# A change to a kernel

A Trainium2 kernel in raw Bass. Each change is traced through the code before it is run; then its result is given, and at the end why.

## The inputs

From the reference program:

~~~python
D_MODEL = 1024
BATCH = 1
SEQ = 512
DEPTH = 1
RMS_EPS = 1e-6
HG_HEADS = 4
HG_DK = 128
HG_DV = 128
HG_WIDTH = 512
HG_CHUNK = 64
RW_HEADS = 8
RW_HEAD = 64
RW_WIDTH = 512
RW_DECAY_LORA = 64
RW_AAA_LORA = 64
RW_GATE_LORA = 128
RW_GN_EPS = 64e-5
RW_COLS = 1792
IN_WIDTHS = (512, 512, 512, 512, 1792, 1024, 1024)
IN_COLS = 5888
PK_HEADS = 8
PK_DIM = 128
PK_HALF = 64
N_KEYS = 128
N_EXPERTS = 16384
PK_TOPK = 16
PEER_BLOCK = 128
PLE_DIM = 256
kernel_name = "hgrn2_rwkv7_peer_hybrid_block"
_drawn_inputs = setup_inputs
def setup_inputs(seed: int = 0) -> dict:
    key = jax.random.key(seed)
    ks = jax.random.split(key, 32)
    f32 = jnp.float32
    def nrm(k, shape, scale):
        return jax.random.normal(k, shape, f32) * scale
    def gain(k, shape):
        return 1.0 + 0.02 * jax.random.normal(k, shape, f32)
    return {
        "x": nrm(ks[0], (BATCH, SEQ, D_MODEL), 1.0),
        "p": nrm(ks[1], (DEPTH, BATCH, SEQ, PLE_DIM), 1.0),
        "norm_mix_w": gain(ks[2], (DEPTH, D_MODEL)),
        "w_in": nrm(ks[3], (DEPTH, D_MODEL, IN_COLS), D_MODEL ** -0.5),
        "hg_lb": nrm(ks[4], (DEPTH + 1, HG_WIDTH), 0.1),
        "hg_norm_w": gain(ks[5], (DEPTH, HG_WIDTH)),
        "rw_mu": jax.random.uniform(ks[6], (DEPTH, RW_COLS), f32),
        "rw_w0": jax.random.uniform(ks[7], (DEPTH, RW_WIDTH), f32, minval=-5.5, maxval=-0.5),
        "rw_w2": nrm(ks[8], (DEPTH, RW_DECAY_LORA, RW_WIDTH), 0.1),
        "rw_a0": nrm(ks[9], (DEPTH, RW_WIDTH), 0.1),
        "rw_a2": nrm(ks[10], (DEPTH, RW_AAA_LORA, RW_WIDTH), 0.1),
        "rw_g2": nrm(ks[11], (DEPTH, RW_GATE_LORA, RW_WIDTH), RW_GATE_LORA ** -0.5),
        "rw_k_k": 0.85 + nrm(ks[12], (DEPTH, RW_WIDTH), 0.02),
        "rw_k_a": gain(ks[13], (DEPTH, RW_WIDTH)),
        "rw_r_k": nrm(ks[14], (DEPTH, RW_WIDTH), 0.1),
        "rw_ln_w": gain(ks[15], (DEPTH, RW_WIDTH)),
        "rw_ln_b": nrm(ks[16], (DEPTH, RW_WIDTH), 0.02),
        "w_branch_hg": nrm(ks[17], (DEPTH, HG_WIDTH, D_MODEL), HG_WIDTH ** -0.5),
        "w_branch_rw": nrm(ks[18], (DEPTH, RW_WIDTH, D_MODEL), RW_WIDTH ** -0.5),
        "w_out": nrm(ks[19], (DEPTH, D_MODEL, D_MODEL), D_MODEL ** -0.5),
        "norm_ffn_w": gain(ks[20], (DEPTH, D_MODEL)),
        "peer_wq": nrm(ks[21], (DEPTH, D_MODEL, PK_HEADS * PK_DIM), D_MODEL ** -0.5),
        "peer_keys": nrm(ks[22], (DEPTH, 2, N_KEYS, PK_HALF), PK_HALF ** -0.5),
        "peer_u": nrm(ks[23], (DEPTH, N_EXPERTS, D_MODEL), D_MODEL ** -0.5),
        "peer_v": nrm(ks[24], (DEPTH, N_EXPERTS, D_MODEL), PK_HEADS ** -0.5),
        "norm_ple_w": gain(ks[25], (DEPTH, D_MODEL)),
        "ple_proj": nrm(ks[26], (DEPTH, PLE_DIM, D_MODEL), PLE_DIM ** -0.5),
        "ple_gate": nrm(ks[27], (DEPTH, D_MODEL, D_MODEL), D_MODEL ** -0.5),
        "final_norm_w": gain(ks[28], (D_MODEL,)),
    }
def setup_inputs(seed=0):
    import zlib
    import numpy as np
    out = dict(_drawn_inputs(seed))
    spreads = {}
    factors = {'hg_lb': 5.641,
     'hg_norm_w': 43.839,
     'rw_w2': 2.951,
     'rw_a0': 2.946,
     'rw_k_k': 126.347,
     'rw_k_a': 4.35,
     'rw_ln_w': 50.81,
     'rw_ln_b': 54.07,
     'norm_ple_w': 200.0,
     'final_norm_w': 20.478,
     'norm_ffn_w': 16.422}
    for name, (base, spread) in spreads.items():
        noise = np.random.default_rng([zlib.crc32(name.encode()), seed]).standard_normal(out[name].shape)
        drawn = base * np.exp(spread * noise) if base else spread * noise
        out[name] = __import__('jax').numpy.asarray(drawn.astype(out[name].dtype))
    for name, factor in factors.items():
        out[name] = (out[name] * factor).astype(out[name].dtype)
    return out
~~~

## The kernel

This version passes the check below. Parts that the changes do not touch are left out, as marked.

~~~python
from contextlib import ExitStack
import concourse.bass as bass
from concourse import mybir
F32 = mybir.dt.float32
I32 = mybir.dt.int32
U32 = mybir.dt.uint32
ALU = mybir.AluOpType
ACT = mybir.ActivationFunctionType
AX = mybir.AxisListType
P = 128
SEQ = 512
D = 1024
KD = D // P
NB = SEQ // P
EPS = 1e-6
GN_EPS = 64e-5
HG_HEADS = 4
RW_HEADS = 8
PAIRS = RW_HEADS // 2
RH = 64
LEVELS = [64, 32, 16, 8, 4, 2, 1]
STRIP = 256
RING = 3
PK_HEADS = 8
N_KEYS = 128
TOPK = 16
PLE = 256
CAND = [TOPK // (i + 1) for i in range(TOPK)]
N_CAND = sum(CAND)
EXP_HALF = 0.6065306597126334
# ... lines 31 to 36 stand in the diff
for _name, _n in [("norm_mix", 8), ("mu", 14), ("w0", 4), ("a0", 4), ("k_k", 4), ("k_a", 4), ("r_k", 4),
                  ("ln_w", 4), ("ln_b", 4), ("lb0", 4), ("lb1", 4), ("hg_norm", 4), ("norm_ple", 8)]:
    COLS[_name] = (_at, _n)
    _at += _n
N_COLS = _at
RW_STRIPS = [14, 10, 11, 8, 9, 12, 13]
FEATURE_STRIPS = RW_STRIPS + [0, 1, 2, 3, 6, 7]
TOKEN_STRIPS = [4, 5]
GATE_STRIPS = list(range(15, 23))
class Link:
    def __init__(self, eng, sem):
        self.eng, self.sem, self.n = eng, sem, 0
    def __call__(self, ins):
        ins.then_inc(self.sem, 1)
        self.n += 1
        self.eng.wait_ge(self.sem, self.n)
    def restart(self):
        self.eng.sem_clear(self.sem)
        self.n = 0
class Core:
    def __init__(self, nc, ctx):
        self.nc, self.phase_sems = nc, []
        self.const = ctx.enter_context(nc.sbuf_tensor("const", [P, 3072], F32))
        self.arena = ctx.enter_context(nc.sbuf_tensor("arena", [P, 97 * SLOT], F32))
        self.bank = [ctx.enter_context(nc.psum_tensor(f"bank{i}", [P, 512], F32)) for i in range(8)]
        at = 0
        def const(n):
            nonlocal at
            at += n
            return self.const[:, at - n:at]
        self.ident = const(P)
        self.ones_pair = const(P)
        self.ones_full = const(P)
        self.mask_t = const(len(LEVELS) * P).rearrange("p (l t) -> p l t", t=P)
        self.mask_n = const(len(LEVELS) * P).rearrange("p (l t) -> p l t", t=P)
        self.causal = const(2 * P).rearrange("p (a t) -> p a t", a=2)
        self.masks = self.const[:, 0:at]
        self.cols = const(N_COLS)
        self.lb = const(4)
        self.one_minus_lb = const(4)
        self.one_minus_ka = const(4)
        self.iota_cand = const(N_CAND)
        self.stats = const(64)
        self.zero_col = const(1)
    def sem(self, name):
        self.phase_sems.append(self.nc.alloc_semaphore(name=name))
        return self.phase_sems[-1]
    def end_phase(self):
# ... lines 85 to 99 left out
def make_constants(core, gp, made):
# ... lines 101 to 107 left out
    did(gp.affine_select(out=core.ident, in_=core.ident, pattern=[[-1, P]], compare_op=ALU.not_equal, fill=1.0,
# ... lines 109 to 119 left out
        for mask, half, lo in ((core.mask_t, 1, 0), (core.mask_n, 0, n_)):
# ... lines 121 to 126 left out
    did(gp.iota(core.iota_cand, pattern=[[1, N_CAND]], base=0, channel_multiplier=0,
                allow_small_or_imprecise_dtypes=True))
    assert n == N_CONSTANTS
def project(core, x, w_in_strips, params, w2, a2, g2):
    nc = core.nc
    m = mixer_inputs(core)
    bank = core.bank
# ... lines 134 to 186 left out
    with nc.Block() as block:
# ... lines 188 to 202 left out
        def _(pe):
# ... lines 204 to 206 left out
            for dk in range(KD):
                for b in range(NB):
                    if dk >= 2 and b == 0:
                        pe.wait_ge(h_ready, dk - 1)
                    ins = pe.transpose(bank[6 + dk % 2][:, b * P:(b + 1) * P], xs[:, b, dk * P:(dk + 1) * P], core.ident)
                ins.then_inc(turned, 1)
            pe.wait_ge(h_ready, KD)
            def strips(i, count):
                for s in range(count):
                    pe.wait_ge(strip_loaded[s], 16 * (i + 1))
                    for half in range(2):
                        tile = 2 * s + half
                        if not (isinstance(i, int) and i == 0):
# ... lines 220 to 256 left out
        def _(act):
# ... lines 258 to 264 left out
            for b in (0, 2):
                act.activation(xs[:, b, :], x_in[:, b, :], ACT.Copy, scale=rstd[:, b:b + 1]).then_inc(scaled_a, 1)
            act.wait_ge(loaded_p, 48)
            for dk in range(KD):
                act.wait_ge(turned, dk + 1)
                act.activation(m["h_t"][:, dk, :], bank[6 + dk % 2][:], ACT.Copy,
# ... lines 271 to 274 left out
            def take_rw(t):
# ... lines 276 to 278 left out
                act.activation(raw[t % 2][:, 1:SEQ + 1], bank[t % 6][:], ACT.Copy).then_inc(cols_taken, 1)
# ... lines 280 to 305 left out
            for j in range(12):
# ... lines 307 to 313 left out
                if not 4 <= j < 8:
                    dest = m["hq"][:, j, :] if j < 4 else m["hgo"][:, j - 8, :]
                    ins = act.activation(dest, bank[t % 6][:], ACT.Copy)
# ... lines 317 to 319 left out
            for t in range(n_feature, n_feature + 2 * NB):
                act.wait_ge(cols_ready, t + 1)
                s, b = divmod(t - n_feature, NB)
                act.activation(m["vh"][:, b, s * STRIP:(s + 1) * STRIP], bank[t % 6][:, 0:STRIP],
                               ACT.Copy).then_inc(cols_taken, 1)
        @block.vector
        def _(v):
# ... lines 327 to 337 left out
            v.tensor_scalar(mean, ssq, 1.0 / D, EPS, ALU.mult, ALU.add).then_inc(ms_ready, 1)
# ... lines 339 to 352 left out
            link(v.tensor_tensor(top, lb_t[:, 2, :], lb_t[:, 3, :], ALU.add))
            link(v.reciprocal(lb_t[:, 0, :], top))
            link(v.tensor_tensor(core.lb, lb_t[:, 2, :], lb_t[:, 0, :], ALU.mult))
            v.tensor_scalar(core.one_minus_lb, core.lb, -1.0, 1.0, ALU.mult, ALU.add)
            at, n = COLS["k_a"]
            link(v.tensor_scalar(core.one_minus_ka, core.cols[:, at:at + n], -1.0, 1.0, ALU.mult, ALU.add))
            def mix_shift(t):
# ... lines 360 to 362 left out
                v.scalar_tensor_tensor(out=dest, in0=diff[:, 0, :], scalar=core.col("mu", c),
                                       in1=raw[t % 2][:, 1:SEQ + 1], op0=ALU.mult, op1=ALU.add).then_inc(mixed, 1)
# ... lines 365 to 372 left out
            for j in range(PAIRS):
# ... lines 374 to 376 left out
                v.tensor_tensor_scan(m["cum"][:, j, :], chunk_ones, m["ld"][:, j, :], 0.0, ALU.mult, ALU.add)
            def finish_kk(j):
                a, k, kk = m["nb"][:, j, :], m["k"][:, j, :], m["kk"][:, j, :]
                v.wait_ge(lora_taken, 2 * j + 2)
                link(v.tensor_scalar(ka[:, 0, :], a, core.col("k_a", j), core.one_minus_ka[:, j:j + 1], ALU.mult, ALU.add))
# ... lines 382 to 391 left out
            for j in range(12):
# ... lines 393 to 399 left out
                elif j < 8:
                    h = j - 4
                    v.tensor_scalar(m["hcum"][:, h, :], sig[:, j % 2, :], core.one_minus_lb[:, h:h + 1],
                                    core.lb[:, h:h + 1], ALU.mult, ALU.add).then_inc(hg_used, 1)
                    v.wait_ge(hg_used, j + 1)
                    v.tensor_scalar(m["hk"][:, h, :], m["hcum"][:, h, :], -1.0, 1.0, ALU.mult,
                                    ALU.add).then_inc(f_ready, 1)
# ... lines 407 to 411 left out
            for h in range(HG_HEADS):
                ins = v.tensor_tensor_scan(m["hcum"][:, h, :], chunk_ones, ln_f[:, h, :], 0.0, ALU.mult, ALU.add)
            link(ins)
def mix(core):
    nc = core.nc
    m = mixer_inputs(core)
    bank = core.bank
# ... lines 419 to 461 left out
    with nc.Block() as block:
# ... lines 463 to 468 left out
        def _(act):
            act.wait_ge(first_state, 1)
            act.nop().then_inc(act_end, 1)
            with act.Fori(0, NB) as c:
# ... lines 473 to 476 left out
                act.activation(v_stage, m["v"][:, :, now], ACT.Copy).then_inc(s["staged"], 1)
                act.activation(v_h, m["vh"][:, bass.ds(c, 1), :], ACT.Copy)
                act.activation(k_stage, m["hk"][:, :, now], ACT.Copy).then_inc(s["staged"], 1)
# ... lines 480 to 488 left out
                act.activation(v_tok, heads_of(bank[6]), ACT.Copy).then_inc(s["tok_taken"], 1)
# ... lines 490 to 494 left out
                act.activation(k_tok, heads_of(bank[7]), ACT.Copy).then_inc(s["tok_taken"], 1)
                act.wait_ge(s["tok_ready"], after("tok_ready", c, 3))
                act.activation(b_tok, heads_of(bank[6]), ACT.Copy).then_inc(s["tok_taken"], 1)
                level_exp(2)
                act.wait_ge(s["tok_ready"], after("tok_ready", c, 4))
                act.activation(k_tok_h, heads_of(bank[7]), ACT.Copy).then_inc(s["tok_taken"], 1)
                for b in range(2):
                    act.wait_ge(s["x_first"], after("x_first", c, b + 1))
                    act.activation(x_n[:, 4 * b:4 * b + 4, :], heads_of(bank[head_bank["z"][b]]),
                                   ACT.Copy).then_inc(s["x_first_taken"], 1)
                for i in range(n_inv):
                    for b in range(2):
                        act.wait_ge(inv_y[b], c * n_inv + i + 1)
                        act.activation(y_sb[:, b], heads_of(bank[head_bank["y"][b]]),
                                       ACT.Copy).then_inc(inv_y_taken[b], 1)
# ... lines 510 to 512 left out
                for e in range(2):
                    ins = act.activation(rhs[:, 4 * e:4 * e + 4, :],
                                         bank[(2, 5)[e]][:, 0:PAIRS * RH].rearrange("p (j v) -> p j v", v=RH), ACT.Copy)
                ins.then_inc(s["rhs_taken"], 1)
                act.wait_ge(s["u_ready"], after("u_ready", c, 1))
                act.activation(u, bank[3][:].rearrange("p (h v) -> p h v", v=RH), ACT.Copy).then_inc(s["u_taken"], 1)
                act.wait_ge(s["hg_out"], after("hg_out", c, 1))
                act.activation(m["hq"][:, :, now], heads_of(bank[0]), ACT.Copy)
                act.wait_ge(s["out_ready"], after("out_ready", c, 1))
                act.activation(m["ld"][:, :, now], heads_of(bank[4]), ACT.Copy).then_inc(act_end, 1)
        @block.vector
        def _(v):
            link = Link(v, vector_link)
            v.wait_ge(first_state, 1)
            v.nop().then_inc(dve_end, 1)
            with v.Fori(0, NB) as c:
# ... lines 529 to 570 left out
                for j in range(PAIRS):
# ... lines 572 to 578 left out
                    if j == 0:
                        v.wait_ge(s["hg_scores"], after("hg_scores", c, 1))
                        v.tensor_tensor(att_t, heads_of(bank[0]), core.ident.unsqueeze(1).to_broadcast([P, HG_HEADS, P]),
                                        ALU.mult).then_inc(s["hg_att"], 1)
                    if j % 2 == 1:
# ... lines 584 to 587 left out
                        v.tensor_tensor(x_t[:, heads, :], x_t[:, heads, :],
                                        core.ident.unsqueeze(1).to_broadcast([P, 4, P]), ALU.add).then_inc(s["xt_first"], 1)
# ... lines 590 to 607 left out
                for h in range(HG_HEADS):
                    v.scalar_tensor_tensor(out=state_h[:, h, :], in0=state_h[:, h, :], scalar=e_inter[:, h, P - 1:P],
                                           in1=heads_of(bank[1])[:, h, :], op0=ALU.mult, op1=ALU.add)
                v.wait_ge(s["state_ready"], after("state_ready", c, 1))
                link(v.tensor_tensor(state, state_0, bank[6][:, 0:PAIRS * RH].rearrange("p (j v) -> p j v", v=RH), ALU.add))
# ... lines 613 to 615 left out
        def _(pe):
            pe.wait_ge(first_state, 1)
            pe.nop().then_inc(pe_end, 1)
            with pe.Fori(0, NB) as c:
# ... lines 620 to 623 left out
                def turn(src, to):
                    for j in range(4):
                        ins = pe.transpose(bank[to][:, j * P:(j + 1) * P], src[:, j, :], core.ident)
# ... lines 627 to 658 left out
                for b in range(2):
# ... lines 660 to 662 left out
                    for j in range(4):
                        ins = pe.transpose(bank[head_bank["z"][b]][:, j * P:(j + 1) * P], x_t[:, 4 * b + j, :], core.ident)
# ... lines 665 to 734 left out
                pe.nop().then_inc(pe_end, 1)
def finish(core, x, w_in_strips, g2, w_branch_hg, w_branch_rw, w_out, norm_ffn, wq):
    nc = core.nc
    m = mixer_inputs(core)
    bank = core.bank
# ... lines 740 to 748 left out
    x2 = core.slots(41, 8, D)[:, X2_AT[0], :]
# ... lines 750 to 787 left out
    with nc.Block() as block:
        @block.sync
        def _(sp):
# ... lines 791 to 804 left out
            sp.dma_start(x2, x[0:P, :]).then_inc(x_loaded, 16)
# ... lines 806 to 808 left out
        def _(pe):
# ... lines 810 to 853 left out
            for half in range(2):
                for k in range(4):
                    dk = 4 * half + k
                    ins = pe.transpose(bank[6 + half][:, k * P:(k + 1) * P], h_tok[:, dk * P:(dk + 1) * P], core.ident)
# ... lines 858 to 871 left out
        def _(act):
            act.wait_ge(g2_loaded, 16)
            act.nop().then_inc(gates_taken, 4)
            with act.Fori(0, PAIRS) as j:
                one = bass.ds(j, 1)
                act.wait_ge(y_done, j + 1)
                act.activation(g2_now, g2_all[:, bass.ds(j * P, P)], ACT.Copy).then_inc(g2_staged, 1)
# ... lines 879 to 893 left out
            act.activation(junk, x2, ACT.Square, accum_out=ssq).then_inc(squares, 1)
            act.wait_ge(ms_ready, 1)
            act.activation(root, mean, ACT.Sqrt).then_inc(x2_rooted, 1)
            for half in range(2):
                act.wait_ge(turned, half + 1)
                act.activation(h_t[:, 4 * half:4 * half + 4, :], bank[6 + half][:].rearrange("p (k t) -> p k t", t=P),
                               ACT.Copy).then_inc(turned_taken, 1)
            for h in range(PK_HEADS):
                act.wait_ge(q_ready, h + 1)
                act.activation(q_t[:, h, :], bank[h % 2][:, 0:P], ACT.Copy).then_inc(turned_taken, 1)
        @block.vector
        def _(v):
            link = Link(v, v_link)
            v.nop().then_inc(y_done, 1)
            with v.Fori(0, PAIRS) as j:
# ... lines 909 to 916 left out
                v.scalar_tensor_tensor(out=yc, in0=bank[4][:], scalar=-1.0 / RH, in1=y, op0=ALU.mult,
                                       op1=ALU.add).then_inc(centred, 1)
                v.wait_ge(o_sum, j + 1)
                v.tensor_scalar(o_root, bank[7][:], 1.0 / P, EPS, ALU.mult, ALU.add).then_inc(rooting, 1)
# ... lines 921 to 923 left out
                v.tensor_scalar(y_root, bank[4][:], 1.0 / RH, GN_EPS, ALU.mult, ALU.add).then_inc(rooting, 1)
# ... lines 925 to 927 left out
                link(v.tensor_scalar(out, yc, col("ln_w"), col("ln_b"), ALU.mult, ALU.add))
                link(v.tensor_tensor(out, out, rk, ALU.add))
# ... lines 930 to 937 left out
            for t in range(KD):
# ... lines 939 to 943 left out
                v.tensor_tensor(merged[:, t, :], gates_0[:, t, :], gates_0[:, KD + t, :], ALU.add).then_inc(merged_ready, 1)
            v.wait_ge(x_loaded, 16)
            for half in range(2):
                v.wait_ge(out_ready, half + 1)
                part = x2[:, half * 512:(half + 1) * 512]
                v.tensor_tensor(part, part, bank[4 + half][:], ALU.add).then_inc(x2_ready, 1)
            v.wait_ge(squares, 1)
            v.tensor_scalar(mean, ssq, 1.0 / D, EPS, ALU.mult, ALU.add).then_inc(ms_ready, 1)
# ... lines 952 to 954 left out
            v.scalar_tensor_tensor(out=h_tok, in0=x2, scalar=rstd, in1=norm_row, op0=ALU.mult,
                                   op1=ALU.mult).then_inc(h_ready, 1)
def experts(core, x, w_out, wq, keys_t, u_emb, v_emb, ple_gate, ple_proj, p_in, final_norm, out):
    nc = core.nc
    bank = core.bank
    m = mixer_inputs(core)
    turns = NB * PK_HEADS // 2
    per_block = PK_HEADS // 2
    picks = 2 * TOPK
    depth = 8
    diags = 4
    uses = picks // depth
    x2, h_tok, q_t = core.slots(41, 8, D), core.slots(33, 8, D), core.slots(49, 8)
    u_ring, v_ring = core.slots(0, 16, D), core.slots(57, 16, D)
# ... lines 969 to 972 left out
    diag = core.slots(31, 1, P)
    onehot = core.arena[:, 91 * SLOT:91 * SLOT + picks * N_CAND]
# ... lines 975 to 997 left out
        ap = core.arena[:, at:at + n]
        at += n
        if dt != F32:
            ap = ap.bitcast(dt)
        return ap if len(shape) == 1 else ap.rearrange("p (a b) -> p a b", b=shape[1])
    top, top_i, top_f = small(4, TOPK), small(4, TOPK, dt=U32), small(4, TOPK)
    cand, cand_id, cand_rest = small(2, N_CAND), small(2, N_CAND), small(2, N_CAND)
    best, best_i, best_f = small(2, TOPK), small(2, TOPK, dt=U32), small(2, TOPK)
    ids_f, shifted, weight = small(picks), small(2, TOPK), small(2, TOPK)
    total, inverse = small(2), small(2)
    gate_next, gate_now = small(2, TOPK), small(2, TOPK)
    ids = small(2, picks, dt=U32)
    dots, gelu, coef = small(2, TOPK), small(2, TOPK), small(2, TOPK)
    assert at <= 31 * SLOT
    keys_zero = core.sem("keys_zeroed")
    keys_loaded = core.sem("keys_loaded")
    ple_loaded = core.sem("ple_weights_loaded")
    u_loaded = [core.sem(f"u_row_loaded{i}") for i in range(depth)]
    v_loaded = [core.sem(f"v_row_loaded{i}") for i in range(depth)]
    u_used = core.sem("u_row_used")
    v_used = core.sem("v_row_used")
    q_staged = core.sem("query_staged")
    sc_ready = core.sem("key_scores_ready")
    sc_taken = core.sem("key_scores_taken")
    ids_ready = core.sem("ids_ready")
    shift_ready = core.sem("best_scores_shifted")
    exp_ready = core.sem("best_scores_exp")
    gelu_ready = core.sem("gelu_ready")
    coef_ready = core.sem("coefficients_ready")
    diag_ready = core.sem("diagonal_ready")
    acc_taken = core.sem("sum_taken")
    v_link = core.sem("experts_vector_link")
    carrier = core.sem("experts_gpsimd_wait_carrier")
    carrier_v = core.sem("experts_vector_wait_carrier")
    carrier_a = core.sem("experts_scalar_wait_carrier")
    branch_ready = core.sem("others_branch_ready")
    branch_used = core.sem("others_branch_used")
    merged_ready = core.sem("others_merged_ready")
    w_out_loaded = [core.sem(f"others_w_out_loaded{i}") for i in range(4)]
    wq_loaded = [core.sem(f"others_wq_loaded{i}") for i in range(4)]
    x_loaded = core.sem("others_x_loaded")
    out_ready = core.sem("others_w_out_summed")
    x2_ready = core.sem("others_x2_ready")
    squares = core.sem("others_squares_summed")
    ms_ready = core.sem("others_mean_squares_ready")
    rooted = core.sem("others_rooted")
    h_ready = core.sem("others_input_ready")
    turned = core.sem("others_input_turned")
# ... lines 1046 to 1051 stand in the diff
    end_ms = core.sem("end_mean_square_ready")
    end_rooted = core.sem("end_rooted")
    end_rstd_ready = core.sem("end_rstd_ready")
    end_turned = core.sem("end_inputs_turned")
    end_turned_taken = core.sem("end_inputs_turned_taken")
    end_gate = core.sem("end_gate_summed")
    end_proj = core.sem("end_proj_summed")
    end_gated = core.sem("end_gated")
# ... lines 1060 to 1065 stand in the diff
        return {5: (0, 1), 6: (2, 3, 4), 7: (5, 6, 7)}.get(q, ())
    with nc.Block() as block:
        @block.sync
        def _(sp):
            sp.wait_ge(keys_zero, 1)
            for c in range(2):
                sp.dma_start(keys[RH * c:RH * (c + 1), c * N_KEYS:(c + 1) * N_KEYS], keys_t[c]).then_inc(keys_loaded, 16)
            for i in range(4):
                sp.wait_ge(branch_ready, 4 * (i + 1))
                sp.dma_start(piece[i], w_out.rearrange("(k p) n -> p k n", p=P)[:, :, i * STRIP:(i + 1) * STRIP],
                             ).then_inc(w_out_loaded[i], 16)
            sp.wait_ge(merged_ready, KD)
            sp.dma_start(x_others, x[P:, :].rearrange("(b p) d -> p b d", p=P)).then_inc(x_loaded, 16)
            for i in range(4):
                sp.wait_ge(out_ready, 3 * (i + 1))
                sp.dma_start(piece[i], wq.rearrange("(k p) n -> p k n", p=P)[:, :, i * STRIP:(i + 1) * STRIP],
                             ).then_inc(wq_loaded[i], 16)
            sp.wait_ge(q_ready, PK_HEADS)
            sp.dma_start(ple_gate_sb, ple_gate.rearrange("(k p) n -> p k n", p=P)).then_inc(ple_loaded, 16)
            sp.dma_start(ple_proj_sb, ple_proj.rearrange("(k p) n -> p k n", p=P)).then_inc(ple_loaded, 16)
            sp.dma_start(p_sb, p_in.rearrange("(b p) d -> p b d", p=P)).then_inc(ple_loaded, 16)
            sp.dma_start(final_row, final_norm.partition_broadcast(P)).then_inc(ple_loaded, 16)
            for b in range(NB):
                sp.wait_ge(end_y, b + 1)
                sp.dma_start(out[b * P:(b + 1) * P, :], y_all[:, b, :]).then_inc(stored, 16)
            sp.wait_ge(stored, 16 * NB)
        @block.gpsimd
        def _(gp):
            gp.memset(keys, 0.0).then_inc(keys_zero, 1)
            def gather(n, parity, half):
                for table, ring, loaded, used in ((u_emb, u_ring, u_loaded, u_used), (v_emb, v_ring, v_loaded, v_used)):
                    for k in range(half * TOPK, (half + 1) * TOPK):
                        gp.wait_ge(used, picks * n + k + 1)
                        gp.sem_inc(carrier, 1)
                        gp.indirect_dma_start(ring[:, k % depth, :], None, table,
                                              bass.IndirectOffsetOnAxis(ap=ids[:, parity, k:k + 1], axis=0),
                                              ).then_inc(loaded[k % depth], 16)
            with gp.Fori(0, turns, 2) as n:
                for parity in range(2):
                    gp.wait_ge(ids_ready, n + parity + 1)
                    gp.sem_inc(carrier, 1)
                    gather(n + parity, parity, 0)
                    gather(n + parity, parity, 1)
        @block.tensor
        def _(pe):
            pe.nop().then_inc(v_used, depth)
            pe.wait_ge(keys_loaded, 32)
            def key_scores(n):
# ... lines 1114 to 1139 left out
            def turn_input(i):
# ... lines 1141 to 1145 left out
                for k in range(4):
                    dk = 4 * (i % 2) + k
                    ins = pe.transpose(bank[3 + i % 2][:, k * P:(k + 1) * P], h_tok[:, 1 + i // 2, dk * P:(dk + 1) * P],
                                       core.ident)
# ... lines 1150 to 1152 left out
                    pe.wait_ge(turned_taken, 6)
                if h >= 2:
                    pe.wait_ge(q_taken, h - 1)
                if h % 2 == 0:
                    pe.wait_ge(wq_loaded[h // 2], 16)
                for k in range(KD):
                    ins = pe.matmul(bank[5 + h % 2][:, 0:SEQ - P], piece[h // 2][:, k, (h % 2) * P:(h % 2 + 1) * P],
                                    h_t[:, k, others], start=(k == 0), stop=(k == KD - 1))
                ins.then_inc(q_ready, 1)
            def rest_of_finish(q):
                if q < 2:
                    for t in range(4 * q, 4 * q + 4):
                        branches(t)
                for i in out_parts(q):
                    output(i)
                if q == 5:
                    for i in range(6):
                        turn_input(i)
                for h in query_heads(q):
                    queries(h)
            def end_inputs(b):
                pe.wait_ge(end_staged, b + 1)
                pe.wait_ge(end_free, b + 1)
                for k in range(2):
                    ins = pe.transpose(bank[7][:, k * P:(k + 1) * P], p_now[:, k * P:(k + 1) * P], core.ident)
                ins.then_inc(end_turned, 1)
                for half in range(2):
                    for k in range(4):
                        dk = 4 * half + k
                        ins = pe.transpose(bank[3 + half][:, k * P:(k + 1) * P], x_now[:, dk * P:(dk + 1) * P], core.ident)
                    ins.then_inc(end_turned, 1)
                pe.wait_ge(ple_loaded, 64)
                for half in range(2):
                    for k in range(KD):
                        if half == 0 and k % 4 == 0:
                            pe.wait_ge(end_turned_taken, 3 * b + 2 + k // 4)
                        ins = pe.matmul(bank[5 + half][:], x_t[:, k, :], ple_gate_sb[:, k, half * 512:(half + 1) * 512],
                                        start=(k == 0), stop=(k == KD - 1))
                    ins.then_inc(end_gate, 1)
            def end_projection(b):
                pe.wait_ge(end_turned_taken, 3 * b + 3)
                for half in range(2):
                    for k in range(2):
                        ins = pe.matmul(bank[(7, 3)[half]][:], p_t[:, k, :], ple_proj_sb[:, k, half * 512:(half + 1) * 512],
                                        start=(k == 0), stop=(k == 1))
                    ins.then_inc(end_proj, 1)
            def turn(n, more, ends=None):
# ... lines 1200 to 1205 stand in the diff
                    if ends is not None and k == 0:
                        end_inputs(ends)
                    if ends is not None and k == TOPK:
# ... lines 1209 to 1219 stand in the diff
                turn(n, True)
            def block_turns(g, last):
                for i in range(per_block):
                    turn(per_block * g + i, not (last and i == per_block - 1), g - 1 if i == 1 else None)
            with pe.Fori(1, NB - 1) as g:
                block_turns(g, False)
            block_turns(NB - 1, True)
            end_inputs(NB - 1)
            end_projection(NB - 1)
        @block.scalar
        def _(act):
            def stage_query(n):
                act.wait_ge(sc_ready, n)
                block_, pair = n // per_block, n % per_block
                act.activation(q_now, q_t[:, bass.ds(2 * pair, 2), bass.ds(block_ * P, P)], ACT.Copy).then_inc(q_staged, 1)
            def head(n, half):
                act.wait_ge(u_used, depth + picks * n + TOPK * (half + 1))
                act.activation(gelu[:, half, :], dots[:, half, :], ACT.Gelu).then_inc(gelu_ready, 1)
# ... lines 1238 to 1243 stand in the diff
                act.wait_ge(shift_ready, n + 1)
                act.activation(weight, shifted, ACT.Exp).then_inc(exp_ready, 1)
            def root_rest():
                act.wait_ge(ms_ready, 1)
                act.activation(root, mean, ACT.Sqrt).then_inc(rooted, 1)
            def rest_of_finish(q):
                if q == 5:
                    for i in range(6):
                        act.wait_ge(turned, i + 1)
                        b = 1 + i // 2
                        act.activation(h_t[:, 4 * (i % 2):4 * (i % 2) + 4, b * P:(b + 1) * P],
                                       bank[3 + i % 2][:].rearrange("p (k t) -> p k t", t=P), ACT.Copy).then_inc(turned_taken, 1)
                for h in query_heads(q):
                    act.wait_ge(q_ready, h + 1)
                    act.activation(q_t[:, h, others], bank[5 + h % 2][:, 0:SEQ - P], ACT.Copy).then_inc(q_taken, 1)
            stage_query(0)
            softmax_exp(0)
            for n in range(per_block):
                if n == per_block - 1:
                    act.wait_ge(q_taken, 2)
                stage_query(n + 1)
                rest_of_finish(2 * n)
                head(n, 0)
                if 2 * n == 4:
                    root_rest()
                softmax_exp(n + 1)
                rest_of_finish(2 * n + 1)
                head(n, 1)
            act.wait_ge(q_taken, PK_HEADS)
            def end_inputs(b):
                act.wait_ge(ple_loaded, 64)
                act.wait_ge(acc_taken, per_block * (b + 1))
                act.wait_ge(end_free, b + 1)
                act.sem_inc(carrier_a, 1)
                x_b = x2[:, bass.ds((b + X2_AT[0]) % NB, 1), :]
                act.activation(p_now, p_sb[:, bass.ds(b, 1), :], ACT.Copy)
                act.activation(x_now, x_b, ACT.Copy).then_inc(end_staged, 1)
                act.activation(y_all[:, bass.ds(b, 1), :], x_b, ACT.Square, accum_out=end_ssq).then_inc(end_squared, 1)
                act.wait_ge(end_turned, 3 * b + 1)
                act.activation(p_t, bank[7][:, 0:2 * P].rearrange("p (k t) -> p k t", t=P), ACT.Copy).then_inc(end_turned_taken, 1)
                for half in range(2):
                    act.wait_ge(end_turned, 3 * b + 2 + half)
                    for k in range(4):
                        dk = 4 * half + k
                        ins = act.activation(x_t[:, dk, :], bank[3 + half][:, k * P:(k + 1) * P], ACT.Copy,
                                             scale=core.col("norm_ple", dk))
                    ins.then_inc(end_turned_taken, 1)
                act.wait_ge(end_ms, 2 * b + 1)
# ... lines 1292 to 1298 left out
            def end_norm(b):
# ... lines 1300 to 1302 left out
                act.activation(y_all[:, bass.ds(b, 1), :], x2[:, bass.ds((b + X2_AT[0]) % NB, 1), :], ACT.Square,
# ... lines 1304 to 1306 left out
            def block_turns(g, last):
                for i in range(per_block):
                    n = per_block * g + i
                    more = not (last and i == per_block - 1)
# ... lines 1311 to 1329 left out
        def _(v):
            link = Link(v, v_link)
            v.nop().then_inc(u_used, depth)
            v.nop().then_inc(end_free, 1)
            def select(n):
# ... lines 1335 to 1355 left out
                for i in range(8):
                    w = CAND[i]
                    v.tensor_tensor(cand[:, :, to:to + w], scores_[:, :, 0, i:i + 1].to_broadcast([P, 2, w]),
                                    scores_[:, :, 1, 0:w], ALU.add)
                    v.scalar_tensor_tensor(out=cand_id[:, :, to:to + w], in0=index_[:, :, 0, i:i + 1].to_broadcast([P, 2, w]),
                                           scalar=float(N_KEYS), in1=index_[:, :, 1, 0:w], op0=ALU.mult, op1=ALU.add)
                    to += w
                v.tensor_tensor(cand[:, :, to:], scores_[:, :, 0, 8:16], scores_[:, :, 1, 0:1].to_broadcast([P, 2, 8]), ALU.add)
                link(v.scalar_tensor_tensor(out=cand_id[:, :, to:], in0=index_[:, :, 0, 8:16], scalar=float(N_KEYS),
                                            in1=index_[:, :, 1, 0:1].to_broadcast([P, 2, 8]), op0=ALU.mult, op1=ALU.add))
# ... lines 1366 to 1378 left out
                v.tensor_tensor(shifted, best, best[:, :, 0:1].to_broadcast([P, 2, TOPK]), ALU.subtract).then_inc(shift_ready, 1)
                link(v.tensor_copy(best_f, best_i))
                hot = onehot.rearrange("p (k c) -> p k c", c=N_CAND)
                link(v.tensor_tensor(hot, best_f.rearrange("p h k -> p (h k)").unsqueeze(2).to_broadcast([P, picks, N_CAND]),
                                     core.iota_cand.unsqueeze(1).to_broadcast([P, picks, N_CAND]), ALU.is_equal))
                hot4 = onehot.rearrange("p (h k c) -> p h k c", h=2, c=N_CAND)
                link(v.tensor_tensor(hot4, hot4, cand_id.unsqueeze(2).to_broadcast([P, 2, TOPK, N_CAND]), ALU.mult))
                link(v.tensor_reduce(ids_f, hot, AX.X, ALU.add))
                v.tensor_copy(ids[:, bass.ds(n % 2, 1), :], ids_f).then_inc(ids_ready, 1)
            def softmax_rest(n):
                v.wait_ge(exp_ready, n + 1)
                link(v.tensor_reduce(total, weight, AX.X, ALU.add))
                link(v.reciprocal(inverse, total))
                link(v.tensor_tensor(gate_next, weight, inverse.unsqueeze(2).to_broadcast([P, 2, TOPK]), ALU.mult))
            def merge(t):
# ... lines 1394 to 1398 left out
                v.tensor_tensor(merged[:, t, :], gates[:, t, :], gates[:, KD + t, :], ALU.add).then_inc(merged_ready, 1)
            def residual(i):
# ... lines 1401 to 1404 left out
                v.tensor_tensor(part, part, bank[3 + i % 4][:, 0:STRIP], ALU.add).then_inc(x2_ready, 1)
            def mean_squares():
# ... lines 1407 to 1411 left out
                v.tensor_scalar(mean, mean, 1.0 / D, EPS, ALU.mult, ALU.add).then_inc(ms_ready, 1)
# ... lines 1413 to 1424 left out
            def take_sum(n):
                for half in range(2):
                    v.wait_ge(v_used, depth + picks * (n + 1))
                    at = (n // per_block + X2_AT[0]) % NB
                    part = x2[:, bass.ds(at, 1), half * 512:(half + 1) * 512]
                    ins = v.tensor_tensor(part, part, bank[half][:], ALU.add)
                ins.then_inc(acc_taken, 1)
                v.wait_ge(acc_taken, n + 1)
                v.sem_inc(carrier_v, 1)
            def end_mean_square(b, i):
                v.wait_ge(end_squared, 2 * b + i + 1)
                v.tensor_scalar((end_mean, mean_3)[i], (end_ssq, ssq_3)[i], 1.0 / D, EPS, ALU.mult, ALU.add).then_inc(end_ms, 1)
            def end_reciprocal(b, i):
                v.wait_ge(end_rooted, 2 * b + i + 1)
                v.reciprocal((end_rstd, rstd_3)[i], (end_root, root_3)[i]).then_inc(end_rstd_ready, 1)
            def end_x_half(b, half):
                cols = slice(half * 512, (half + 1) * 512)
                v.wait_ge(end_gated, 2 * b + half + 1)
                v.wait_ge(end_proj, 2 * b + half + 1)
                link(v.tensor_tensor(x_now[:, cols], x_now[:, cols], bank[(7, 3)[half]][:], ALU.mult))
                x_b = x2[:, bass.ds((b + X2_AT[0]) % NB, 1), cols]
                v.tensor_tensor(x_b, x_b, x_now[:, cols], ALU.add).then_inc(end_x, 1)
            def end_output(b):
                v.wait_ge(end_rstd_ready, 2 * b + 2)
                v.scalar_tensor_tensor(out=y_all[:, bass.ds(b, 1), :], in0=x2[:, bass.ds((b + X2_AT[0]) % NB, 1), :],
                                       scalar=rstd_3, in1=final_row, op0=ALU.mult, op1=ALU.mult).then_inc(end_y, 1)
            def end_step(b, q, k):
                if (q, k) == (2, 5):
                    end_mean_square(b, 0)
                if (q, k) == (2, 11):
                    end_reciprocal(b, 0)
                if q == 3 and k in (11, 13):
                    end_x_half(b, (k - 11) // 2)
                if (q, k) == (3, 15):
                    v.wait_ge(end_x, 2 * b + 2)
                    v.sem_inc(end_free, 1)
                if (q, k) == (4, 5):
                    end_mean_square(b, 1)
                if (q, k) == (4, 11):
                    end_reciprocal(b, 1)
                if (q, k) == (4, 13):
                    end_output(b)
            def dot_products(n, half, i=None, b=None):
                h = h_tok[:, bass.ds(n // per_block, 1), :]
                for k in range(half * TOPK, (half + 1) * TOPK):
                    v.wait_ge(u_loaded[k % depth], 16 * (uses * n + k // depth + 1))
                    row = u_ring[:, k % depth, :]
                    v.scalar_tensor_tensor(out=row, in0=row, scalar=1.0, in1=h, op0=ALU.mult, op1=ALU.mult,
                                           accum_out=dots[:, half, k % TOPK:k % TOPK + 1]).then_inc(u_used, 1)
                    if isinstance(n, int) and n < per_block:
                        rest_of_finish(2 * n + half, k % TOPK)
                    if k == 9 and not (isinstance(n, int) and n == 0):
                        take_sum(n - 1)
                    if i in (1, 2):
                        end_step(b, 2 * i + half, k % TOPK)
# ... lines 1480 to 1485 stand in the diff
                link(v.tensor_copy(gate_now, gate_next))
                dot_products(n, 0, i, b)
                coefficients(n, 0)
                norms = isinstance(n, int) and n == 2
                if norms:
                    mean_squares()
                if more:
# ... lines 1493 to 1502 stand in the diff
            link.restart()
            for n in range(per_block):
                turn(n, True)
            def block_turns(g, last):
                for i in range(per_block):
                    turn(per_block * g + i, not (last and i == per_block - 1), i, g - 1)
            with v.Fori(1, NB - 1) as g:
                block_turns(g, False)
            block_turns(NB - 1, True)
            take_sum(turns - 1)
            b = NB - 1
            end_mean_square(b, 0)
            end_reciprocal(b, 0)
            end_x_half(b, 0)
            end_x_half(b, 1)
            end_mean_square(b, 1)
            end_reciprocal(b, 1)
            end_output(b)
def hybrid_block(nc, x, strips, params, w2, a2, g2, w_branch_hg, w_branch_rw, w_out, norm_ffn, wq, keys_t, u_emb, v_emb,
                 ple_gate, ple_proj, p_in, final_norm, out):
    with ExitStack() as ctx:
        core = Core(nc, ctx)
        project(core, x, strips, params, w2, a2, g2)
        core.end_phase()
        mix(core)
        finish(core, x, strips, g2, w_branch_hg, w_branch_rw, w_out, norm_ffn, wq)
        experts(core, x, w_out, wq, keys_t, u_emb, v_emb, ple_gate, ple_proj, p_in, final_norm, out)
def kernel(**inputs):
    import numpy as np
    import concourse.bacc as bacc
    from concourse.bass_utils import run_bass_kernel_spmd
    a = {name: np.asarray(value) for name, value in inputs.items()}
    vectors = [a["norm_mix_w"], a["rw_mu"], a["rw_w0"], a["rw_a0"], a["rw_k_k"], a["rw_k_a"], a["rw_r_k"], a["rw_ln_w"],
               a["rw_ln_b"], a["hg_lb"][0], a["hg_lb"][1], a["hg_norm_w"], a["norm_ple_w"]]
    arrays = {
        "x": a["x"][0],
        "w_in_strips": a["w_in"][0].reshape(KD, P, -1, STRIP).transpose(2, 1, 0, 3),
        "params": np.concatenate([vector.reshape(-1, P).T for vector in vectors], axis=1),
        "w2": a["rw_w2"][0], "a2": a["rw_a2"][0], "g2": a["rw_g2"][0],
        "w_branch_hg": a["w_branch_hg"][0], "w_branch_rw": a["w_branch_rw"][0], "w_out": a["w_out"][0],
        "norm_ffn": a["norm_ffn_w"][0], "wq": a["peer_wq"][0], "keys_t": a["peer_keys"][0].transpose(0, 2, 1),
        "u_emb": a["peer_u"][0], "v_emb": a["peer_v"][0], "ple_gate": a["ple_gate"][0], "ple_proj": a["ple_proj"][0],
        "p_in": a["p"][0, 0], "final_norm": a["final_norm_w"],
    }
    arrays = {name: np.ascontiguousarray(value) for name, value in arrays.items()}
    nc = bacc.Bacc("TRN2", target_bir_lowering=False, num_devices=1)
    args = [nc.dram_tensor(name, value.shape, mybir.dt.from_np(value.dtype), kind="ExternalInput").ap()
# ... lines 1550 to 1554 left out
~~~

## The check

Each version is built for the chip and then run in the instruction-level simulator with its race detector on. The run must end, and the outputs must be finite and agree with the reference within bounds. A version can fail by a data race, a semaphore race, a deadlock, NaN or inf, wrong values, a read of memory that it has not written, or a refusal by the build. The simulator fills memory that was never written with NaN and refuses most reads of bytes that still belong to an earlier tile. The race detector takes semaphore waits and drains, with what follows from them, as order. Queue order serves between TensorE's matmuls and transposes, except in the row-tile case below; on another engine it does not order a compute instruction's write after an earlier compute instruction's read, whatever the distance. It also counts as data races, when nothing orders them, two engines on one PSUM bank and 32-partition quadrant, reads included; two matmuls from different row tiles of one tiling mode into one bank and quadrant; and two Pool instructions in which different Q7 cores both read or both write the same 16 partitions, the cores being counted from each operand's start partition. A wait on an engine's compute instruction covers its earlier compute instructions. Most reads of SBUF or PSUM bytes last written under another tensor's name are refused, padding included.

## Change 1, to the kernel above

~~~diff
--- before.py
+++ after.py
@@ -31,6 +31,7 @@
 LOWEST = -3.0e38
 N_CONSTANTS = 9 + 6 * len(LEVELS)
 SLOT = 512
+VECTOR_ROWS = [9, 11, 13, 15, 17, 19, 21, 23, 25, 27, 29, 31]
 X2_AT = [3, 0, 1, 2]
 COLS = {}
 _at = 0
@@ -1046,6 +1047,7 @@
     turned_taken = core.sem("others_input_turned_taken")
     q_ready = core.sem("others_queries_ready")
     q_taken = core.sem("others_queries_taken")
+    v_added = core.sem("v_row_added_by_vector")
     end_free = core.sem("end_buffers_free")
     end_staged = core.sem("end_inputs_staged")
     end_squared = core.sem("end_squares_summed")
@@ -1060,6 +1062,10 @@
     end_x = core.sem("end_x_ready")
     end_y = core.sem("end_output_ready")
     stored = core.sem("end_output_stored")
+    def vector_sums(n, k):
+        return isinstance(n, int) and n < per_block and k in VECTOR_ROWS
+    def vector_count(n, k):
+        return len(VECTOR_ROWS) * n + sum(row <= k for row in VECTOR_ROWS)
     def out_parts(q):
         return {2: range(0, 5), 3: range(5, 10), 4: range(10, 12)}.get(q, ())
     def query_heads(q):
@@ -1200,6 +1206,7 @@
                 if more:
                     key_scores(n + 1)
                 first_block = isinstance(n, int) and n < per_block
+                last_row = max(k for k in range(picks) if not vector_sums(n, k))
                 for k in range(picks):
                     if first_block and k % TOPK == 0:
                         rest_of_finish(2 * n + k // TOPK)
@@ -1209,11 +1216,15 @@
                         end_projection(ends)
                     if k == 0 and not (isinstance(n, int) and n == 0):
                         pe.wait_ge(acc_taken, n)
+                    if vector_sums(n, k):
+                        pe.wait_ge(v_added, vector_count(n, k))
+                        pe.nop().then_inc(v_used, 1)
+                        continue
                     pe.wait_ge(v_loaded[k % depth], 16 * (uses * n + k // depth + 1))
                     pe.wait_ge(diag_ready, picks * n + k + 1)
                     for half in range(2):
                         ins = pe.matmul(bank[half][:], diag[:, k % diags, :], v_ring[:, k % depth, half * 512:(half + 1) * 512],
-                                        start=(k == 0), stop=(k == picks - 1))
+                                        start=(k == 0), stop=(k == last_row))
                     ins.then_inc(v_used, 1)
             key_scores(0)
             for n in range(per_block):
@@ -1238,6 +1249,9 @@
                 act.wait_ge(coef_ready, 2 * n + half + 1)
                 for k in range(TOPK * half, TOPK * (half + 1)):
                     act.wait_ge(v_used, depth + picks * n + k - diags + 1)
+                    if vector_sums(n, k):
+                        act.nop().then_inc(diag_ready, 1)
+                        continue
                     act.activation(diag[:, k % diags, :], core.ident, ACT.Copy,
                                    scale=coef[:, half, k % TOPK:k % TOPK + 1]).then_inc(diag_ready, 1)
             def softmax_exp(n):
@@ -1480,6 +1494,17 @@
             def coefficients(n, half):
                 v.wait_ge(gelu_ready, 2 * n + half + 1)
                 v.tensor_tensor(coef[:, half, :], gelu[:, half, :], gate_now[:, half, :], ALU.mult).then_inc(coef_ready, 1)
+            def add_rows(n, half):
+                if not any(vector_sums(n, k) for k in range(TOPK * half, TOPK * (half + 1))):
+                    return
+                v.wait_ge(coef_ready, 2 * n + half + 1)
+                for k in range(TOPK * half, TOPK * (half + 1)):
+                    if vector_sums(n, k):
+                        v.wait_ge(v_loaded[k % depth], 16 * (uses * n + k // depth + 1))
+                        x_b = x2[:, X2_AT[0], :]
+                        v.scalar_tensor_tensor(out=x_b, in0=v_ring[:, k % depth, :], scalar=coef[:, half, k % TOPK:k % TOPK + 1],
+                                               in1=x_b, op0=ALU.mult, op1=ALU.add).then_inc(v_added, 1)
+                        v.wait_ge(v_added, vector_count(n, k))
             def turn(n, more, i=None, b=None):
                 if not (isinstance(n, int) and n == 0):
                     v.wait_ge(coef_ready, 2 * n)
@@ -1493,10 +1518,12 @@
                     select(n + 1)
                 if norms:
                     normed()
+                add_rows(n, 0)
                 dot_products(n, 1, i, b)
                 coefficients(n, 1)
                 if more:
                     softmax_rest(n + 1)
+                add_rows(n, 1)
                 link.restart()
             select(0)
             softmax_rest(0)
~~~

### Trace

1. The hunks in order.
- `VECTOR_ROWS`: the twelve odd rows 9 to 31.
- `v_added`: one new semaphore in `experts`.
- `vector_sums` and `vector_count`: helpers. The first is true only for Python-integer n in 0..3 and k in the list; the second is 12n plus the rank of k.
- Tensor `turn`: `last_row`. For a listed row it waits on `v_added`, increments `v_used` from a nop and skips both matmuls into banks 0 and 1.
- Scalar `head`: for a listed row it keeps the `v_used` wait, but a nop increments `diag_ready`.
- `add_rows`: Vector reads `v_ring` and `coef`, and updates the `x2` slot `X2_AT[0]` = 3.
- Vector `turn`: `add_rows(n, 0)` goes after `normed()`, and `add_rows(n, 1)` after `softmax_rest`.

2. Counts. For n = 0 the listed rows give `vector_count` 1 (k=9), 2 (11), up to 12 (k=31). For n = 1, k=9 gives 13. For n = 2, k=9 gives 24 + 1 = 25. For n = 3, k=31 gives 48. Vector increments `v_added` once per row in that same order, so targets and increments agree. In the looped turns n is symbolic, `vector_sums` is false and nothing changes. `v_used` and `diag_ready` still rise by 32 a turn, so `depth + picks * n + ...` stays right.

3. Accumulation flags. `last_row` is 30 for n < 4 and 31 otherwise. Row 0 is never listed, so `start=(k == 0)` still opens each turn. Banks 0 and 1 then hold 20 rows, and `x2` receives the other 12 directly. `take_sum(n)` adds the banks to the same slot for block 0, since `(n // per_block + X2_AT[0]) % NB` is 3 for n < 4. The sum is complete and no row is counted twice.

4. Operands and neighbours of the new Vector instruction. `in0` is a [128, 1024] F32 row in SBUF, the scalar is a [128, 1] F32 column, and `in1` and `out` are the same [128, 1024] slot element for element. These are legal for Vector. The slot was filled by `finish` through the same arena. `coef` is ordered by `v.wait_ge(coef_ready, 2 * n + half + 1)`, and each add is followed by a wait on `v_added`. The add after `take_sum(n-1)` is covered by that function's `v.wait_ge(acc_taken, n + 1)`. The slot is ordered.

5. Is a ring slot overwritten too early? Row 17 goes into slot 1 and its gather waits for `v_used >= 32n + 18`, which is 8 + 10 rows, the tenth being row 9. Row 9's increment comes from a nop behind `pe.wait_ge(v_added, vector_count(n, k))`, so Vector's read is over. A second question concerns the matmul before the nop. The Trainium skill's PSUM page says a nop on the sequencer can signal while an earlier matmul is still in flight, so row 8's read of slot 0 may still run when row 9's nop brings the count to the value that frees slot 0. On silicon this is a weak point. The check as described lets a wait on an engine's instruction cover its earlier ones, so it probably raises no report there. It remains a lesser suspicion.

6. Circular waits in turn 0. Vector runs `dot_products(0, 0)`, `coefficients(0, 0)`, `select(1)`, `add_rows(0, 0)`. The add of row 9 needs its gather, hence `v_used >= 10`, meaning rows 0 and 1 used by Tensor. Those need `diag_ready` 1 and 2, which Scalar gives in `head(0, 0)` after `coef_ready` 1. Scalar at k=13 needs `v_used >= 8 + 13 - 4 + 1 = 18`: ten rows used, including row 9. Vector reaches row 9 without needing Scalar to leave `head(0, 0)`: `select(1)` works on the scores from Tensor's `key_scores(1)`, issued before row 0, and Scalar's `stage_query(1)` precedes `head(0, 0)`. Tensor's `rest_of_finish(0)` pairs with Vector work inside the preceding `dot_products(0, 0)`. So rows 9, 11, 13 and 15 go through.

7. Second half of turn 0. `add_rows(0, 1)` follows `softmax_rest(1)`, which waits `exp_ready` 2. Scalar supplies it from `softmax_exp(1)`, between `head(0, 0)` and `head(0, 1)`. `head(0, 0)` can finish, since it needs only rows up to 11, which `add_rows(0, 0)` has added. `head(0, 1)` needs rows up to 27. Those depend on `add_rows(0, 1)`, whose earlier waits do not ask for the end of `head(0, 1)`; `gelu_ready` comes at its beginning. Turn 1 has the same shape, and its `take_sum(0)` at k == 9 comes before any add. No circle is found in these two.

8. Turn 2 differs. On Vector `norms` is true: `mean_squares()`, `select(3)`, `normed()`, then `add_rows(2, 0)`. On Scalar the order is `head(n, 0)`, then `if 2 * n == 4: root_rest()`, and `root_rest` executes `act.activation(root, mean, ACT.Sqrt).then_inc(rooted, 1)`. What must Scalar pass before that root? In `head(2, 0)` at k=13 it stands at `act.wait_ge(v_used, depth + picks * n + k - diags + 1)`, which is 8 + 64 + 13 - 4 + 1 = 82. That is 74 rows in all, so turn 2's row 9 must be used. Rows 0 to 8 of that turn bring the count only to 8 + 64 + 9 = 81.

9. The 82nd increment comes from Tensor's row 9 and from nowhere else: `pe.wait_ge(v_added, vector_count(n, k))` with target 25. After turns 0 and 1 `v_added` is 24. The 25th increment is the first add in `add_rows(2, 0)`, behind `normed()` in Vector's program.

10. Does `normed()` need the root? Its body lies in left-out lines. The printed lines show Scalar producing `root` from the `mean` that `mean_squares` made ready through `ms_ready`, signalled on `rooted`. The name and place of `normed()`, right after the selection that hides the root's latency, make it the consumer: normalised rows need the reciprocal of `root`. No other printed line waits on `rooted`. The queries of q=5 need `turn_input` of the rows normalised here, so it cannot wait for a later turn. On that reading Vector stands in `normed()` for `rooted`, Scalar stands in `head(2, 0)` at 82, and Tensor stands at row 9 for 25.

11. Can anything break the circle? GpSimd may run up to eight rows ahead and load row 9 early, but loading adds nothing to `v_added`. Scalar's listed rows still perform the `v_used` wait before the nop. Before the change, row 9 depended only on the gather and the diagonal, so `head(2, 0)` ended without Vector; now it depends on Vector. All three queues run in program order, so no schedule avoids it.

12. Weighing. The circle among Scalar, Tensor and Vector in turn 2 is met on every schedule, provided `normed()` waits for the root. The nop's early `v_used` increment is earlier in time but only possible, and it is covered by how the check treats an engine's earlier instructions. Sums, flags and operands hold. The forecast is that the run stops in turn 2 with the three engines waiting on each other.

Verdict before the run: it deadlocks (chance of passing: 8 in 100).

### Result

The version failed with a semaphore race.

~~~text
SemaphoreRace: Activation (I-5778) increments semaphore 204:diagonal_ready from 9 to 10 and is not ordered after PE (I-3556)'s wait for it >= 7, which can be met by Activation (I-5772) (incremented it to 7) and also by this update: on hardware the wait may pass after either.
~~~

## Trying a fix

Activation's nop for row 9 of turn 0 raises `diag_ready` from 9 to 10. Its `v_used` wait is for 8 + 9 - 4 + 1 = 14, so it proves rows 0 to 5 used, not that diagonals 6 to 8 are made. The added nop runs on the sequencer and can increment before row 6's activation I-5772, so PE's wait for 7 may be met by either. The repair must put each nop behind its engine's earlier increments: a wait on its own semaphore does so and leaves every total alone. Tensor's added `v_used` nop has the same slip, which step 5 discounted. Steps 8 to 10 describe a circle in turn 2, likely real although `normed()` is left out; `add_rows(n, 0)` must precede it, because `root_rest` cannot precede `head(2, 0)`.

~~~diff
--- before.py
+++ after.py
@@ -1219,4 +1219,5 @@
                     if vector_sums(n, k):
                         pe.wait_ge(v_added, vector_count(n, k))
+                        pe.wait_ge(v_used, depth + picks * n + k)
                         pe.nop().then_inc(v_used, 1)
                         continue
@@ -1251,4 +1252,5 @@
                     act.wait_ge(v_used, depth + picks * n + k - diags + 1)
                     if vector_sums(n, k):
+                        act.wait_ge(diag_ready, picks * n + k)
                         act.nop().then_inc(diag_ready, 1)
                         continue
@@ -1517,7 +1519,7 @@
                 if more:
                     select(n + 1)
+                add_rows(n, 0)
                 if norms:
                     normed()
-                add_rows(n, 0)
                 dot_products(n, 1, i, b)
                 coefficients(n, 1)
~~~

Before row k's nop, `diag_ready` stands at 32n + k and `v_used` at 8 + 32n + k once the earlier rows finish, so both new waits can be met and no count changes. In turn 2 the adds let Scalar leave `head(2, 0)` and make the root before Vector needs it. The moved adds touch slot 3 only, apart from the rows that are normalised. The remaining risk is an order hidden in left-out lines or another semaphore race; a pass is likely. Chance of passing: 85 in 100.

The patched version passed the check.

The run confirms that the patched version meets the check; it was not run on a chip. The waits cure the nop race: Scalar and Tensor let their earlier rows finish before each nop. The message names Scalar's nop only; the wait before Tensor's nop rests on the same rule, and no run tested it alone. That the repair "must put each nop behind its engine's earlier increments" is too strong: for `diag_ready`, counting only real diagonals, with Tensor's targets lowered to match, would also serve. Moving `add_rows` rests on a guess about `normed()`, and no run tested it alone. "Must precede it" is too strong: the root could also stand inside `head`, after its `coef_ready` wait.

## Why change 1 failed

The deciding rule is on the Trainium skill's PSUM page: an increment on a nop is no completion signal, because the sequencer waits only for earlier instructions to be dispatched. In the passing kernel every increment of these two counts inside a turn sat on an activation or a matmul, and those finish in order. A chip can be harmed too: by that rule a matmul may take a stale diagonal (not run).

The trace in hindsight. Step 5 cited the right rule but applied it only to `pe.nop().then_inc(v_used, 1)`, and played it down because "the check as described lets a wait on an engine's instruction cover its earlier ones". A nop is sequencer work, so that cover was assumed; the message shows that the detector does not grant it to Scalar's nop. Step 12 repeated the assumption, and its forecast of a stop in turn 2 was not what the run reported.

Step 2 treated `diag_ready` as sound because its totals agree, and no step put Scalar's nop under the same rule. The printed lines sufficed: activations stand just before the nop, and its `v_used` wait does not reach them.

Steps 8 to 12 recount correctly (82 needed, 81 available without row 9). The circle depends on `normed()` waiting for the root, which was inferred, and it lies in turn 2, after this race in turn 0. It stays likely but was never run: the patched version does the adds before `normed()`, so Tensor's row 9 no longer depends on the root.

To carry over. When a skipped iteration replaces an engine instruction's increment by a nop on the same semaphore, test whether that nop can fill a count meant for an earlier instruction still in flight. Matching totals do not settle it.
